# A change to a kernel

A Trainium2 kernel in Tile. Each change is traced through the code before it is run; then its result is given, and at the end why.

## The reference

~~~python
import numpy as np
def setup_inputs():
    batch, seq_len, d_model = (16, 2048, 256)
    return {'w': np.random.randn(d_model).astype(np.float32) * 0.1, 'u': np.random.randn(d_model).astype(np.float32), 'k': np.random.randn(batch, seq_len, d_model).astype(np.float32), 'v': np.random.randn(batch, seq_len, d_model).astype(np.float32)}
def reference(w: np.ndarray, u: np.ndarray, k: np.ndarray, v: np.ndarray) -> np.ndarray:
    batch, seq_len, d_model = k.shape
    output = np.zeros_like(v)
    for b in range(batch):
        aa = np.zeros(d_model, dtype=np.float32)
        bb = np.zeros(d_model, dtype=np.float32)
        pp = np.full(d_model, -1e+38, dtype=np.float32)
        for t in range(seq_len):
            kk = k[b, t, :].copy()
            vv = v[b, t, :].copy()
            ww = u + kk
            qq = np.maximum(pp, ww)
            e1 = np.exp(pp - qq)
            e2 = np.exp(ww - qq)
            output[b, t, :] = (e1 * aa + e2 * vv) / (e1 * bb + e2 + 1e-08)
            ww = pp - w + kk
            qq = np.maximum(ww, kk)
            e1 = np.exp(ww - qq)
            e2 = np.exp(kk - qq)
            aa = e1 * aa + e2 * vv
            bb = e1 * bb + e2
            pp = qq
    return output.astype(np.float32)
import numpy as _np_drawn
_drawn = setup_inputs
def setup_inputs():
    _np_drawn.random.seed(64133007)
    return _drawn()
~~~

## The kernel

This version passes the check below.

~~~python
from contextlib import ExitStack
import concourse.bass as bass
import concourse.tile as tile
from concourse import bass_utils, mybir
from concourse._compat import with_exitstack
F32 = mybir.dt.float32
F32R = mybir.dt.float32r
BF16 = mybir.dt.bfloat16
ALU = mybir.AluOpType
ACT = mybir.ActivationFunctionType
@with_exitstack
def kernel_body(
    ctx: ExitStack,
    tc: tile.TileContext,
    w: bass.AP,
    u: bass.AP,
    k: bass.AP,
    v: bass.AP,
    out: bass.AP,
):
    nc = tc.nc
    K = tc.keep_in_program_order
    PE, DVE, SC, POOL, SP = nc.tensor, nc.vector, nc.scalar, nc.gpsimd, nc.sync
    B, T, Dm = k.shape
    HS = 63
    TC = 2 * HS
    T0 = T % TC
    NST = T // TC
    D = 2 * Dm
    GB = T0
    NG = 3
    NH = NG * GB
    AHEAD = 5
    LAG = 9
    RS = 2.0 ** -43
    LNRS = 43 * 0.6931471805599453
    CAP = 68.0
    consts = ctx.enter_context(tc.tile_pool(name="consts", bufs=1))
    vpool = ctx.enter_context(tc.tile_pool(name="vpool", bufs=AHEAD + 1))
    ezpool = ctx.enter_context(tc.tile_pool(name="ezpool", bufs=6))
    rpool = ctx.enter_context(tc.tile_pool(name="rpool", bufs=3))
    opool = ctx.enter_context(tc.tile_pool(name="opool", bufs=3))
    small = ctx.enter_context(tc.tile_pool(name="small", bufs=2))
    tiny = ctx.enter_context(tc.tile_pool(name="tiny", bufs=1))
    psx = ctx.enter_context(tc.tile_pool(name="psx", bufs=1, space=bass.MemoryType.PSUM))
    psd = ctx.enter_context(tc.tile_pool(name="psd", bufs=1, space=bass.MemoryType.PSUM))
    psn = ctx.enter_context(tc.tile_pool(name="psn", bufs=1, space=bass.MemoryType.PSUM))
    pst = ctx.enter_context(tc.tile_pool(name="pst", bufs=1, space=bass.MemoryType.PSUM))
    K(SC.preload_act_table_set("natural_log_exp_and_others"))
    pairs = [("head", 0), ("head", 1)]
    for c in range(NST):
        for p in range(4):
            pairs.append((c, p))
    NP = len(pairs)
    kr_of, vr_of = {}, {}
    def is_head(n):
        return n < 2
    def tiles_of(n):
        return 1 if n == 1 else 2
    def head_view(x, g):
        b = 6 * g
        e = min(b + 6, B)
        return e - b, x[b:e, 0:T0, :].rearrange("n t d -> t n d")
    kms = [consts.tile([128, 4, Dm], F32R, tag=f"km{j}", name=f"km{j}") for j in range(AHEAD + 1)]
    def load(n):
        kr = kms[n % (AHEAD + 1)]
        vr = vpool.tile([128, 4, Dm], BF16, tag="vr", name="vr")
        kr_of[n], vr_of[n] = kr, vr
        if is_head(n):
            if n == 1:
                K(DVE.memset(kr[64:96, 0:2, :].bitcast(F32), 0.0))
                K(DVE.memset(vr[64:96, 0:2, :], 0.0))
            for t, x in ((kr, k), (vr, v)):
                for g in range(NG):
                    b = 6 * g + 4 * n
                    e = min(b + 2 * tiles_of(n), B)
                    if b < e:
                        K(POOL.dma_start(out=t[g * GB:(g + 1) * GB, 0:e - b, :],
                                         in_=x[b:e, 0:T0, :].rearrange("n t d -> t n d")))
        else:
            c, p = pairs[n]
            t0 = T0 + c * TC
            for t, x in ((kr, k), (vr, v)):
                K(POOL.dma_start(out=t[0:TC, :, :],
                                 in_=x[4 * p:4 * p + 4, t0:t0 + TC, :].rearrange("n t d -> t n d")))
    crow = opool.tile([128, 8, Dm], F32, tag="ot", name="crow")[:, 0:4, :]
    K(DVE.memset(crow[96:128], 0.0))
    for r, x in ((NH, w), (NH + 1, u), (TC, w), (TC + 1, u)):
        K(POOL.dma_start(out=crow[r:r + 1, :, :], in_=bass.AP(
            tensor=x.tensor, offset=x.offset, ap=[[0, 1], [0, 4], list(x.ap[0])])))
    for t in kms:
        K(DVE.tensor_copy(t[96:128, :, :], crow[96:128, :, :]))
    for n in range(AHEAD):
        load(n)
    M1 = consts.tile([128, 128], F32, tag="M1", name="M1")
    I1 = consts.tile([128, 128], F32, tag="I1", name="I1")
    cc = consts.tile([128, 8], F32, tag="cc", name="cc")
    GE, NE = ALU.is_ge, ALU.not_equal
    def select(ap, cmp, fill, base, cm, n, step):
        K(POOL.affine_select(out=ap, in_=ap, pattern=[[step, n]], compare_op=cmp,
                             fill=fill, base=base, channel_multiplier=cm))
    IO = consts.tile([128, 128], F32, tag="IO", name="IO")
    IOh = consts.tile([128, 128], F32, tag="IOh", name="IOh")
    K(POOL.memset(M1, -1.0))
    select(M1, GE, 0.0, -1, -1, 128, 1)
    K(POOL.memset(I1, 0.0))
    select(I1, NE, 1.0, 0, -1, 128, 1)
    K(POOL.memset(cc, 0.0))
    for j, r in enumerate((NH, NH + 1, TC, TC + 1)):
        select(cc[:, j:j + 1], NE, 1.0, r, -1, 1, 0)
    K(POOL.memset(cc[:, 4:5], 0.5))
    select(cc[:, 4:5], GE, 0.0, -HS, 1, 1, 0)
    select(cc[:, 4:5], GE, 0.0, TC - 1, -1, 1, 0)
    K(POOL.iota(IOh[:, 0:NH], pattern=[[0, NG], [1, GB]], base=0, channel_multiplier=0,
                allow_small_or_imprecise_dtypes=True))
    K(POOL.iota(IO[:, 0:TC], pattern=[[0, 2], [1, HS]], base=0, channel_multiplier=0,
                allow_small_or_imprecise_dtypes=True))
    def matrix(name, dt):
        return consts.tile([128, 128], dt, tag=name, name=name)
    def fill(ap, value):
        K(DVE.memset(ap.bitcast(F32) if ap.dtype == F32R else ap, value))
    def head_blocks(f):
        fill(f[0:GB, GB:NH], 0.0)
        fill(f[GB:2 * GB, 2 * GB:NH], 0.0)
    def step_matrices(name, rows, N, io):
        E, Z = matrix("NLE" + name, F32R), matrix("NLZ" + name, F32R)
        cw, cu = cc[:, rows:rows + 1], cc[:, rows + 1:rows + 2]
        K(DVE.scalar_tensor_tensor(E[:, 0:N], io[:, 0:N], cw, M1[:, 0:N], ALU.mult, ALU.add))
        K(DVE.scalar_tensor_tensor(Z[:, 0:N], I1[:, 0:N], cu, E[:, 0:N], ALU.add, ALU.add))
        K(DVE.tensor_scalar(E[:, 0:N], E[:, 0:N], cw, None, ALU.add))
        return E, Z
    NLEh, NLZh = step_matrices("h", 0, NH, IOh)
    for f in (NLEh, NLZh):
        head_blocks(f)
        fill(f[:, NH:128], 0.0)
    for g in range(NG):
        fill(NLEh[g * GB:(g + 1) * GB, NH + g:NH + g + 1], 0.5)
    K(DVE.tensor_single_scalar(NLEh[96:98, NH:NH + NG], cc[96:98, 0:1].broadcast_to([2, NG]),
                               -0.5 * GB, op=ALU.mult))
    def more_matrices():
        NLE, NLZ = step_matrices("", 2, TC, IO)
        for f in (NLE, NLZ):
            fill(f[0:HS, HS:TC], 0.0)
            fill(f[:, TC:128], 0.0)
        K(DVE.tensor_single_scalar(NLE[96:128, TC:128], cc[96:128, 2:3].broadcast_to([32, 2]),
                                   -0.5 * HS, op=ALU.mult))
        fill(NLE[0:HS, TC:TC + 1], 0.5)
        K(DVE.scalar_tensor_tensor(NLE[:, TC + 1:128], cc[:, 2:3], -0.5 * HS, cc[:, 4:5], ALU.mult, ALU.add))
        OHh = consts.tile([128, 256], BF16, tag="OHh", name="OHh")
        fill(OHh, 0.0)
        for g in range(NG):
            fill(OHh[g * GB:(g + 1) * GB, 128 + 3 * g:129 + 3 * g], 1.0)
        OH = consts.tile([128, 256], BF16, tag="OH", name="OH")
        fill(OH, 0.0)
        fill(OH[0:HS, 128:129], 1.0)
        fill(OH[:, 136:137], 1.0)
        fill(OH[0:HS, 136:137], 0.0)
        Id, IdN, Lh, LhN, Lf, LfN = [matrix(x, BF16) for x in ("Id", "IdN", "Lh", "LhN", "Lf", "LfN")]
        K(DVE.tensor_copy(Id, I1))
        K(DVE.tensor_single_scalar(IdN, I1, RS, op=ALU.mult))
        for t, s in ((Lh, 1.0), (LhN, RS)):
            K(DVE.tensor_single_scalar(t, M1, -s, op=ALU.mult))
            head_blocks(t)
            fill(t[:, NH:128], 0.0)
        Lx = matrix("Lx", F32)
        K(DVE.tensor_scalar(Lx, M1, -1.0, None, ALU.mult))
        fill(Lx[0:HS, HS:TC], 0.0)
        K(DVE.tensor_scalar(Lx[:, 0:HS], Lx[:, 0:HS], cc[:, 2:3], None, ALU.add))
        K(DVE.tensor_scalar(Lx[:, HS:TC], Lx[:, HS:TC], cc[:, 3:4], None, ALU.add))
        fill(Lx[:, TC:128], 0.0)
        K(DVE.tensor_copy(Lf, Lx))
        K(DVE.tensor_single_scalar(LfN, Lx, RS, op=ALU.mult))
        return NLE, NLZ, OHh, OH, Id, IdN, Lh, LhN, Lf, LfN
    EZ, X_of = {}, {}
    def logs(n):
        kr = NH + 2 if is_head(n) else 128
        X = psx.tile([128, 2, 2, D], F32, tag="X", name="X")
        km = kr_of.pop(n).rearrange("p (i n) d -> p i (n d)", i=2)
        for q, m in enumerate((NLEh, NLZh) if is_head(n) else (NLE, NLZ)):
            for i in range(tiles_of(n)):
                K(PE.matmul(X[:, q, i, :], m[0:kr, :], km[0:kr, i, :], start=True, stop=True))
        X_of[n] = X
    def ez_of(n):
        j = 2 * (n % 2)
        return EZ[n // 2][:, :, j:j + tiles_of(n), :]
    def exps(n):
        if n % 2 == 0:
            EZ[n // 2] = ezpool.tile([128, 4, 4, D], BF16, tag="ez", name="ez")
        i = tiles_of(n)
        K(SC.activation(ez_of(n)[:, 0:2], X_of.pop(n)[:, :, 0:i, :], ACT.Exp))
    def times_v(n):
        ez = ez_of(n)
        i = tiles_of(n)
        r = NH if is_head(n) else TC
        vb = vr_of.pop(n).rearrange("p (i n) d -> p i (n d)", i=2)
        K(DVE.tensor_mul(ez[0:r, 2:4], ez[0:r, 0:2],
                         vb[0:r, 0:i, :].unsqueeze(1).broadcast_to([r, 2, i, D])))
    TOT, SUMS, FAC = {}, {}, {}
    def step_of(n):
        return -1 if n < 2 else (n - 2) // 4
    def first_of(c):
        return 0 if c < 0 else 4 * c + 2
    def last_of(c):
        return 1 if c < 0 else 4 * c + 5
    def sums(n):
        c = step_of(n)
        head = c < 0
        if n == first_of(c):
            TOT[c] = pst.tile([128, D], F32, tag="tot", name="tot")
        r = NH if head else TC
        for i in range(tiles_of(n)):
            for q in range(2):
                row = 16 * q + (2 * n + i if head else 2 * ((n - 2) % 4) + i)
                oh = OHh if head else OH
                K(PE.matmul(TOT[c], oh[0:r, 128 - row:256 - row], ez_of(n)[0:r, 2 * q, i, :],
                            start=n == first_of(c) and i == 0 and q == 0,
                            stop=n == last_of(c) and i == tiles_of(n) - 1 and q == 1,
                            skip_group_check=True))
    def gather_factors(n):
        if n % 2 == 0:
            return
        c, G = step_of(n), n // 2
        head = c < 0
        if c not in FAC:
            FAC[c] = small.tile([64, 2, 64], BF16, tag="fac", name="fac")
        f = FAC[c]
        if head:
            for g in range(NG):
                e = min(3 * g + 3, 8)
                K(SP.dma_start(out=f[24 * g:8 * e, 0, :],
                               in_=EZ[G][NH + g:NH + g + 1, 0, 0:e - 3 * g, :].rearrange(
                                   "o i (x c) -> o (i x) c", c=64)))
        else:
            p = 32 * ((n - 2) % 4 // 2)
            for h in range(2):
                K(SP.dma_start(out=f[p:p + 32, h, :],
                               in_=EZ[G][TC + h:TC + h + 1, 0, :, :].rearrange("o i (x c) -> o (i x) c", c=64)))
    def copy_sums(c):
        ts = tiny.tile([32, D], F32, tag="ts", name="ts")
        K(DVE.tensor_copy(ts, TOT.pop(c)[0:32, :]))
        t = small.tile([64, 2, 2, 64], F32, tag="tsum", name="tsum")
        for h in range(1 if c < 0 else 2):
            for q in range(2):
                r = 16 * q + 8 * h
                K(SP.dma_start(out=t[:, h, q, :], in_=ts[r:r + 8, :].rearrange("r (x c) -> r x c", c=64)))
        SUMS[c] = t
    st = {}
    def state_logs(c):
        lf = tiny.tile([64, 2, 64], F32, tag="lf", name="lf")
        H = 1 if c < 0 else 2
        K(SC.activation(lf[:, 0:H, :], FAC.pop(c)[:, 0:H, :], ACT.Ln))
        st[c, "lf"] = lf
    def state_offsets(c):
        lf = st.pop((c, "lf"))
        S = small.tile([64, 3, 64], F32, tag="S", name="S")
        ex = tiny.tile([64, 4, 64], F32, tag="ex", name="ex")
        if c < 0:
            K(DVE.tensor_copy(S[:, 2, :], lf[:, 0, :]))
            K(DVE.scalar_tensor_tensor(ex[:, 2, :], S[:, 2, :], 0.0, lf[:, 0, :], ALU.max, ALU.subtract))
        else:
            K(DVE.tensor_copy(S[:, 0, :], st.pop((c - 1, "S"))[:, 2, :]))
            for h in range(2):
                K(DVE.scalar_tensor_tensor(S[:, h + 1, :], S[:, h, :], 0.0, lf[:, h, :], ALU.max, ALU.add))
            K(DVE.tensor_scalar(ex[:, 0:2, :], S[:, 1:3, :], -1.0, 0.0, ALU.mult, ALU.max))
            K(DVE.scalar_tensor_tensor(ex[:, 2:4, :], S[:, 1:3, :], 0.0, lf, ALU.max, ALU.subtract))
        st[c, "S"] = S
        st[c, "ex"] = ex
    def state_weights(c):
        g = tiny.tile([64, 4, 64], F32, tag="g", name="g")
        sl = slice(2, 3) if c < 0 else slice(0, 4)
        K(SC.activation(g[:, sl, :], st.pop((c, "ex"))[:, sl, :], ACT.Exp, scale=-2.0))
        st[c, "g"] = g
    AB = {}
    def state_chain(c):
        g, t = st.pop((c, "g")), SUMS.pop(c)
        nxt = small.tile([64, 2, 2, 64], F32, tag="AB", name="AB")
        if c < 0:
            K(POOL.tensor_mul(nxt[:, 0], t[:, 0], g[:, 2:3, :].broadcast_to([64, 2, 64])))
        else:
            cur = AB[c]
            tb = tiny.tile([64, 2, 2, 64], F32, tag="tb", name="tb")
            K(POOL.tensor_mul(tb, t, g[:, 2:4, :].unsqueeze(2).broadcast_to([64, 2, 2, 64])))
            for h in range(2):
                dst = cur[:, 1] if h == 0 else nxt[:, 0]
                da = tiny.tile([64, 2, 64], F32, tag=f"da{h}", name=f"da{h}")
                K(POOL.tensor_mul(da, cur[:, h], g[:, h:h + 1, :].broadcast_to([64, 2, 64])))
                K(POOL.tensor_add(dst, da, tb[:, h]))
        AB[c + 1] = nxt
    def inject_logs(c):
        y = tiny.tile([64, 2, 64], F32, tag="y", name="y")
        K(SC.activation(y, AB[c][:, :, 0, :], ACT.Ln, scale=RS))
        st[c, "y"] = y
    def inject_min(c):
        m = tiny.tile([64, 2, 64], F32, tag="m", name="m")
        K(DVE.tensor_scalar(m, st.pop((c, "y")), -0.5, 0.5 * (CAP - LNRS), ALU.mult, ALU.add))
        m2 = tiny.tile([64, 2, 64], F32, tag="m2", name="m2")
        K(DVE.scalar_tensor_tensor(m2, st[c, "S"][:, 0:2, :], 0.0, m, ALU.max, ALU.min))
        st[c, "m"] = m2
    def inject_weights(c):
        f = tiny.tile([64, 2, 64], F32, tag="phi", name="phi")
        K(SC.activation(f, st.pop((c, "m")), ACT.Exp, scale=2.0))
        st[c, "phi"] = f
    def inject(c):
        f = st.pop((c, "phi"))
        ab = small.tile([64, 2, 2, 64], BF16, tag="ab16", name="ab16")
        K(POOL.tensor_mul(ab, AB.pop(c), f.unsqueeze(2).broadcast_to([64, 2, 2, 64])))
        for j in range(2):
            for h in range(2):
                for q in range(2):
                    K(SP.dma_start(out=EZ[1 + 2 * c + j][TC + h:TC + h + 1, 2 * q, :, :].rearrange(
                                       "o i (x c) -> o (i x) c", c=64),
                                   in_=ab[32 * j:32 * j + 32, h, q, :]))
    DEN, RD, OT, NUM = {}, {}, {}, {}
    def den(n):
        rl, ri = (NH, NH) if is_head(n) else (128, TC)
        d = psd.tile([128, 2, D], F32, tag="den", name="den")
        for m, r, q in (((Lh if is_head(n) else Lf), rl, 0), (Id, ri, 1)):
            for i in range(tiles_of(n)):
                K(PE.matmul(d[:, i, :], m[0:r, :], ez_of(n)[0:r, q, i, :], start=q == 0, stop=q == 1,
                            skip_group_check=True))
        DEN[n] = d
    def recip(n):
        r = NH if is_head(n) else TC
        i = tiles_of(n)
        rd = rpool.tile([128, 2, D], F32, tag="rd", name="rd")
        K(SC.activation(rd[0:r, 0:i, :], DEN.pop(n)[0:r, 0:i, :], ACT.Ln, scale=RS))
        K(SC.activation(rd[0:r, 0:i, :], rd[0:r, 0:i, :], ACT.Exp, scale=-1.0))
        RD[n] = rd
    def num(n, i):
        if i >= tiles_of(n):
            return
        rl, ri = (NH, NH) if is_head(n) else (128, TC)
        d = psn.tile([128, D], F32, tag="num", name="num")
        for m, r, q in (((LhN if is_head(n) else LfN), rl, 2), (IdN, ri, 3)):
            K(PE.matmul(d, m[0:r, :], ez_of(n)[0:r, q, i, :], start=q == 2, stop=q == 3,
                        skip_group_check=True))
        NUM[n, i] = d
    def mult(n, i):
        if i >= tiles_of(n):
            return
        if n % 2 == 0 and i == 0:
            OT[n // 2] = opool.tile([128, 8, Dm], F32, tag="ot", name="ot")
        r = NH if is_head(n) else TC
        o = OT[n // 2].rearrange("p (i n) d -> p i (n d)", n=2)
        K(DVE.tensor_mul(o[0:r, 2 * (n % 2) + i, :], NUM.pop((n, i))[0:r, :], RD[n][0:r, i, :]))
    def store(n):
        RD.pop(n)
        if n % 2 == 0:
            return
        G = n // 2
        o = OT.pop(G)
        EZ.pop(G)
        if G == 0:
            for g in range(NG):
                nb, dst = head_view(out, g)
                K(POOL.dma_start(out=dst, in_=o[g * GB:(g + 1) * GB, 0:nb, :]))
        else:
            c, p = pairs[2 * G]
            t0 = T0 + c * TC
            K(POOL.dma_start(out=out[4 * p:4 * p + 8, t0:t0 + TC, :].rearrange("n t d -> t n d"),
                             in_=o[0:TC, :, :]))
    later = {}
    for c in range(-1, NST):
        s = last_of(c)
        work = [(s + 1, "sums", copy_sums), (s + 2, "exp", state_logs), (s + 2, "dve", state_offsets),
                (s + 2, "act", state_weights), (s + 3, "pool", state_chain)]
        if c >= 0:
            work += [(s + 3, "act", inject_logs), (s + 4, "first", inject_min),
                     (s + 4, "exp", inject_weights), (s + 4, "pool", inject)]
        for slot, where, f in work:
            later.setdefault((slot, where), []).append((f, c))
    def small_work(n, where):
        for f, c in later.pop((n, where), []):
            f(c)
    logs(0)
    NLE, NLZ, OHh, OH, Id, IdN, Lh, LhN, Lf, LfN = more_matrices()
    for n in range(NP + LAG + 1):
        q, qp = n - LAG, n - LAG - 1
        live, out_q, out_qp = n < NP, 0 <= q < NP, 0 <= qp < NP
        if n + AHEAD < NP:
            load(n + AHEAD)
        small_work(n, "first")
        if live:
            exps(n)
            gather_factors(n)
        small_work(n, "exp")
        if 0 < n <= NP:
            sums(n - 1)
        small_work(n, "sums")
        if out_qp:
            num(qp, 0)
        if out_q:
            den(q)
            recip(q)
        if out_qp:
            mult(qp, 0)
            num(qp, 1)
        small_work(n, "pool")
        if live:
            times_v(n)
        if out_qp:
            mult(qp, 1)
            store(qp)
        if n + 1 < NP:
            logs(n + 1)
        small_work(n, "dve")
        small_work(n, "act")
    assert not later
_INS = ['w', 'u', 'k', 'v']
_OUTS = [((16, 2048, 256), 'float32')]
def kernel(**inputs):
    import numpy as _np
    import concourse.bacc as _bacc
    import concourse.tile as _tile
    from concourse import mybir as _mybir
    from concourse.bass_utils import run_bass_kernel_spmd as _run
    nc = _bacc.Bacc("TRN2", target_bir_lowering=False, num_devices=1)
    arrays, args = {}, []
    for name in _INS:
        a = _np.ascontiguousarray(inputs[name])
        if a.dtype.kind in "iu":
            a = a.astype(_np.int64)
        arrays[f"in_{name}_dram"] = a
        args.append(nc.dram_tensor(f"in_{name}_dram", a.shape, _mybir.dt.from_np(a.dtype), kind="ExternalInput").ap())
    for i, (shape, dtype) in enumerate(_OUTS):
        dt = _mybir.dt.from_np(_np.dtype(dtype))
        args.append(nc.dram_tensor(f"out_{i}_dram", shape, dt, kind="ExternalOutput").ap())
    with _tile.TileContext(nc) as tc:
        kernel_body(tc, *args)
    r = _run(nc, [arrays], core_ids=[0])
    got = tuple(r.results[0][f"out_{i}_dram"] for i in range(len(_OUTS)))
    return got[0]
~~~

## The check

Each version is built for the chip and then run in the instruction-level simulator with its race detector on. The run must end, and the outputs must be finite and agree with the reference within bounds. A version can fail by a data race, a semaphore race, a deadlock, NaN or inf, wrong values, a read of memory that it has not written, or a refusal by the build. The simulator fills memory that was never written with NaN and refuses most reads of bytes that still belong to an earlier tile. Tile gives a tile its slot at its first write; tiles of one tag take their slots in the order in which the code first writes them, while other ready work may be reordered; a deadlock over slots is found when the kernel is built. The race detector takes semaphore waits and drains, with what follows from them, as order. Queue order serves between TensorE's matmuls and transposes, except in the row-tile case below; on another engine it does not order a compute instruction's write after an earlier compute instruction's read, whatever the distance. It also counts as data races, when nothing orders them, two engines on one PSUM bank and 32-partition quadrant, reads included; two matmuls from different row tiles of one tiling mode into one bank and quadrant; and two Pool instructions in which different Q7 cores both read or both write the same 16 partitions, the cores being counted from each operand's start partition. A wait on an engine's compute instruction covers its earlier compute instructions. Most reads of SBUF or PSUM bytes last written under another tensor's name are refused, padding included.

## Change 1, to the kernel above

~~~diff
--- before.py
+++ after.py
@@ -22,371 +22,279 @@
     K = tc.keep_in_program_order
     PE, DVE, SC, POOL, SP = nc.tensor, nc.vector, nc.scalar, nc.gpsimd, nc.sync
     B, T, Dm = k.shape
-    HS = 63
+    HS = 64
     TC = 2 * HS
-    T0 = T % TC
     NST = T // TC
     D = 2 * Dm
-    GB = T0
-    NG = 3
-    NH = NG * GB
-    AHEAD = 5
+    NP = 4 * NST
+    RING = 12
+    AHEAD = 6
     LAG = 9
-    RS = 2.0 ** -43
-    LNRS = 43 * 0.6931471805599453
-    CAP = 68.0
+    RS = 2.0 ** -20
+    CAP = 54.0
     consts = ctx.enter_context(tc.tile_pool(name="consts", bufs=1))
-    vpool = ctx.enter_context(tc.tile_pool(name="vpool", bufs=AHEAD + 1))
-    ezpool = ctx.enter_context(tc.tile_pool(name="ezpool", bufs=6))
-    rpool = ctx.enter_context(tc.tile_pool(name="rpool", bufs=3))
+    kpool = ctx.enter_context(tc.tile_pool(name="kpool", bufs=AHEAD))
+    vpool = ctx.enter_context(tc.tile_pool(name="vpool", bufs=6))
+    vbpool = ctx.enter_context(tc.tile_pool(name="vbpool", bufs=4))
+    rpool = ctx.enter_context(tc.tile_pool(name="rpool", bufs=2))
     opool = ctx.enter_context(tc.tile_pool(name="opool", bufs=3))
     small = ctx.enter_context(tc.tile_pool(name="small", bufs=2))
     tiny = ctx.enter_context(tc.tile_pool(name="tiny", bufs=1))
     psx = ctx.enter_context(tc.tile_pool(name="psx", bufs=1, space=bass.MemoryType.PSUM))
     psd = ctx.enter_context(tc.tile_pool(name="psd", bufs=1, space=bass.MemoryType.PSUM))
     psn = ctx.enter_context(tc.tile_pool(name="psn", bufs=1, space=bass.MemoryType.PSUM))
-    pst = ctx.enter_context(tc.tile_pool(name="pst", bufs=1, space=bass.MemoryType.PSUM))
+    psm = ctx.enter_context(tc.tile_pool(name="psm", bufs=1, space=bass.MemoryType.PSUM))
     K(SC.preload_act_table_set("natural_log_exp_and_others"))
-    pairs = [("head", 0), ("head", 1)]
-    for c in range(NST):
-        for p in range(4):
-            pairs.append((c, p))
-    NP = len(pairs)
-    kr_of, vr_of = {}, {}
-    def is_head(n):
-        return n < 2
-    def tiles_of(n):
-        return 1 if n == 1 else 2
-    def head_view(x, g):
-        b = 6 * g
-        e = min(b + 6, B)
-        return e - b, x[b:e, 0:T0, :].rearrange("n t d -> t n d")
-    kms = [consts.tile([128, 4, Dm], F32R, tag=f"km{j}", name=f"km{j}") for j in range(AHEAD + 1)]
-    def load(n):
-        kr = kms[n % (AHEAD + 1)]
-        vr = vpool.tile([128, 4, Dm], BF16, tag="vr", name="vr")
-        kr_of[n], vr_of[n] = kr, vr
-        if is_head(n):
-            if n == 1:
-                K(DVE.memset(kr[64:96, 0:2, :].bitcast(F32), 0.0))
-                K(DVE.memset(vr[64:96, 0:2, :], 0.0))
-            for t, x in ((kr, k), (vr, v)):
-                for g in range(NG):
-                    b = 6 * g + 4 * n
-                    e = min(b + 2 * tiles_of(n), B)
-                    if b < e:
-                        K(POOL.dma_start(out=t[g * GB:(g + 1) * GB, 0:e - b, :],
-                                         in_=x[b:e, 0:T0, :].rearrange("n t d -> t n d")))
+    kr_of, vr_of, VB = {}, {}, {}
+    def v_mode(n):
+        return "dve" if n < 8 or n % 2 == 0 else "dma"
+    def load(n, kq=None, vq=None):
+        c, p = divmod(n, 4)
+        src = [x[4 * p:4 * p + 4, c * TC:(c + 1) * TC, :].rearrange("n t d -> t n d") for x in (k, v)]
+        kr = kpool.tile([128, 4, Dm], F32, tag="kr", name="kr")
+        K((kq or POOL).dma_start(out=kr, in_=src[0]))
+        kr_of[n] = kr
+        if v_mode(n) == "dma":
+            vb = vbpool.tile([128, 4, Dm], BF16, tag="vb", name="vb")
+            K(POOL.dma_start(out=vb, in_=src[1]))
+            VB[n] = vb
         else:
-            c, p = pairs[n]
-            t0 = T0 + c * TC
-            for t, x in ((kr, k), (vr, v)):
-                K(POOL.dma_start(out=t[0:TC, :, :],
-                                 in_=x[4 * p:4 * p + 4, t0:t0 + TC, :].rearrange("n t d -> t n d")))
-    crow = opool.tile([128, 8, Dm], F32, tag="ot", name="crow")[:, 0:4, :]
-    K(DVE.memset(crow[96:128], 0.0))
-    for r, x in ((NH, w), (NH + 1, u), (TC, w), (TC + 1, u)):
-        K(POOL.dma_start(out=crow[r:r + 1, :, :], in_=bass.AP(
-            tensor=x.tensor, offset=x.offset, ap=[[0, 1], [0, 4], list(x.ap[0])])))
-    for t in kms:
-        K(DVE.tensor_copy(t[96:128, :, :], crow[96:128, :, :]))
-    for n in range(AHEAD):
-        load(n)
+            vr = vpool.tile([128, 4, Dm], F32, tag="vr", name="vr")
+            K((vq or POOL).dma_start(out=vr, in_=src[1]))
+            vr_of[n] = vr
+    wuf = consts.tile([128, 2, Dm], F32, tag="wuf", name="wuf")
+    K(DVE.memset(wuf, 0.0))
     M1 = consts.tile([128, 128], F32, tag="M1", name="M1")
     I1 = consts.tile([128, 128], F32, tag="I1", name="I1")
-    cc = consts.tile([128, 8], F32, tag="cc", name="cc")
+    K(DVE.memset(M1, -1.0))
+    K(DVE.memset(I1, 0.0))
+    load(0, SP, SC)
+    for r, x in ((0, w), (1, u)):
+        for g in range(4):
+            K((SP if r == 0 else SC).dma_start(out=wuf[32 * g + r:32 * g + r + 1, :, :], in_=bass.AP(
+                tensor=x.tensor, offset=x.offset, ap=[[0, 1], [0, 2], list(x.ap[0])])))
+    load(1, SP, SC)
     GE, NE = ALU.is_ge, ALU.not_equal
-    def select(ap, cmp, fill, base, cm, n, step):
-        K(POOL.affine_select(out=ap, in_=ap, pattern=[[step, n]], compare_op=cmp,
+    def select(ap, cmp, fill, base, cm, pattern):
+        K(POOL.affine_select(out=ap, in_=ap, pattern=pattern, compare_op=cmp,
                              fill=fill, base=base, channel_multiplier=cm))
-    IO = consts.tile([128, 128], F32, tag="IO", name="IO")
-    IOh = consts.tile([128, 128], F32, tag="IOh", name="IOh")
-    K(POOL.memset(M1, -1.0))
-    select(M1, GE, 0.0, -1, -1, 128, 1)
-    K(POOL.memset(I1, 0.0))
-    select(I1, NE, 1.0, 0, -1, 128, 1)
-    K(POOL.memset(cc, 0.0))
-    for j, r in enumerate((NH, NH + 1, TC, TC + 1)):
-        select(cc[:, j:j + 1], NE, 1.0, r, -1, 1, 0)
-    K(POOL.memset(cc[:, 4:5], 0.5))
-    select(cc[:, 4:5], GE, 0.0, -HS, 1, 1, 0)
-    select(cc[:, 4:5], GE, 0.0, TC - 1, -1, 1, 0)
-    K(POOL.iota(IOh[:, 0:NH], pattern=[[0, NG], [1, GB]], base=0, channel_multiplier=0,
-                allow_small_or_imprecise_dtypes=True))
-    K(POOL.iota(IO[:, 0:TC], pattern=[[0, 2], [1, HS]], base=0, channel_multiplier=0,
-                allow_small_or_imprecise_dtypes=True))
     def matrix(name, dt):
         return consts.tile([128, 128], dt, tag=name, name=name)
     def fill(ap, value):
         K(DVE.memset(ap.bitcast(F32) if ap.dtype == F32R else ap, value))
-    def head_blocks(f):
-        fill(f[0:GB, GB:NH], 0.0)
-        fill(f[GB:2 * GB, 2 * GB:NH], 0.0)
-    def step_matrices(name, rows, N, io):
-        E, Z = matrix("NLE" + name, F32R), matrix("NLZ" + name, F32R)
-        cw, cu = cc[:, rows:rows + 1], cc[:, rows + 1:rows + 2]
-        K(DVE.scalar_tensor_tensor(E[:, 0:N], io[:, 0:N], cw, M1[:, 0:N], ALU.mult, ALU.add))
-        K(DVE.scalar_tensor_tensor(Z[:, 0:N], I1[:, 0:N], cu, E[:, 0:N], ALU.add, ALU.add))
-        K(DVE.tensor_scalar(E[:, 0:N], E[:, 0:N], cw, None, ALU.add))
-        return E, Z
-    NLEh, NLZh = step_matrices("h", 0, NH, IOh)
-    for f in (NLEh, NLZh):
-        head_blocks(f)
-        fill(f[:, NH:128], 0.0)
-    for g in range(NG):
-        fill(NLEh[g * GB:(g + 1) * GB, NH + g:NH + g + 1], 0.5)
-    K(DVE.tensor_single_scalar(NLEh[96:98, NH:NH + NG], cc[96:98, 0:1].broadcast_to([2, NG]),
-                               -0.5 * GB, op=ALU.mult))
-    def more_matrices():
-        NLE, NLZ = step_matrices("", 2, TC, IO)
-        for f in (NLE, NLZ):
-            fill(f[0:HS, HS:TC], 0.0)
-            fill(f[:, TC:128], 0.0)
-        K(DVE.tensor_single_scalar(NLE[96:128, TC:128], cc[96:128, 2:3].broadcast_to([32, 2]),
-                                   -0.5 * HS, op=ALU.mult))
-        fill(NLE[0:HS, TC:TC + 1], 0.5)
-        K(DVE.scalar_tensor_tensor(NLE[:, TC + 1:128], cc[:, 2:3], -0.5 * HS, cc[:, 4:5], ALU.mult, ALU.add))
-        OHh = consts.tile([128, 256], BF16, tag="OHh", name="OHh")
-        fill(OHh, 0.0)
-        for g in range(NG):
-            fill(OHh[g * GB:(g + 1) * GB, 128 + 3 * g:129 + 3 * g], 1.0)
-        OH = consts.tile([128, 256], BF16, tag="OH", name="OH")
+    select(M1, GE, 0.0, -1, -1, [[1, 128]])
+    select(I1, NE, 1.0, 0, -1, [[1, 128]])
+    COf = matrix("COf", F32)
+    for h in range(2):
+        K(POOL.iota(COf[HS * h:HS * h + HS, :], pattern=[[0, 2], [1, HS]], base=-HS // 2 - h, channel_multiplier=0,
+                    allow_small_or_imprecise_dtypes=True))
+    for g in (2, 3):
+        select(COf, NE, 1.0, -32 * g - 1, 1, [[0, 128]])
+    load(2)
+    load(3)
+    NLE, NLZ, CO = matrix("NLE", F32R), matrix("NLZ", F32R), matrix("CO", F32R)
+    K(DVE.tensor_scalar(NLE, M1, 0.5, None, ALU.add))
+    for h in range(2):
+        fill(NLE[HS * h:HS * h + HS, HS * (1 - h):HS * (2 - h)], 0.0)
+    K(DVE.tensor_tensor(NLZ, NLE, I1, ALU.add))
+    WU = consts.tile([128, D], F32R, tag="WU", name="WU")
+    K(DVE.tensor_copy(WU, wuf.rearrange("p n d -> p (n d)")))
+    K(DVE.tensor_copy(CO, COf))
+    for n in range(4, AHEAD):
+        load(n)
+    mats = {}
+    def sum_matrices():
+        OH = consts.tile([128, 40], BF16, tag="OH", name="OH")
         fill(OH, 0.0)
-        fill(OH[0:HS, 128:129], 1.0)
-        fill(OH[:, 136:137], 1.0)
-        fill(OH[0:HS, 136:137], 0.0)
-        Id, IdN, Lh, LhN, Lf, LfN = [matrix(x, BF16) for x in ("Id", "IdN", "Lh", "LhN", "Lf", "LfN")]
-        K(DVE.tensor_copy(Id, I1))
-        K(DVE.tensor_single_scalar(IdN, I1, RS, op=ALU.mult))
-        for t, s in ((Lh, 1.0), (LhN, RS)):
-            K(DVE.tensor_single_scalar(t, M1, -s, op=ALU.mult))
-            head_blocks(t)
-            fill(t[:, NH:128], 0.0)
+        for h in range(2):
+            fill(OH[HS * h:HS * h + HS, 8 + h:9 + h], 1.0)
+            fill(OH[HS * h:HS * h + 1, 16 + h:17 + h], 1.0)
+        Sel = consts.tile([128, 3, 2, 4, 2], F32, tag="Sel", name="Sel")
+        fill(Sel, 0.0)
+        for j, r in ((0, 64), (1, 0), (2, 8)):
+            select(Sel[:, j], NE, 1.0, -r, 1, [[-1, 2], [-2, 4], [-32, 2]])
+        mats["OH"], mats["Sel"] = OH, Sel.rearrange("p a h c i -> p (a h) (c i)")
+    def out_matrices():
         Lx = matrix("Lx", F32)
-        K(DVE.tensor_scalar(Lx, M1, -1.0, None, ALU.mult))
-        fill(Lx[0:HS, HS:TC], 0.0)
-        K(DVE.tensor_scalar(Lx[:, 0:HS], Lx[:, 0:HS], cc[:, 2:3], None, ALU.add))
-        K(DVE.tensor_scalar(Lx[:, HS:TC], Lx[:, HS:TC], cc[:, 3:4], None, ALU.add))
-        fill(Lx[:, TC:128], 0.0)
-        K(DVE.tensor_copy(Lf, Lx))
-        K(DVE.tensor_single_scalar(LfN, Lx, RS, op=ALU.mult))
-        return NLE, NLZ, OHh, OH, Id, IdN, Lh, LhN, Lf, LfN
-    EZ, X_of = {}, {}
+        K(DVE.tensor_single_scalar(Lx, M1, -1.0, op=ALU.mult))
+        for h in range(2):
+            select(Lx, NE, 1.0, -(HS * h + HS - 1), 1, [[0, 128]])
+        for h in range(2):
+            fill(Lx[HS * h:HS * h + HS, HS * (1 - h):HS * (2 - h)], 0.0)
+        for name, x, s in (("Id", I1, 1.0), ("IdN", I1, RS), ("L", Lx, 1.0), ("LN", Lx, RS)):
+            t = matrix(name, BF16)
+            K(DVE.tensor_single_scalar(t, x, s, op=ALU.mult))
+            mats[name] = t
+    EZR = consts.tile([128, 4, RING, 2, D], BF16, tag="EZR", name="EZR")
+    KM, X_of = {}, {}
+    def ez(n):
+        return EZR[:, :, n % RING]
+    def round_k(n):
+        km = consts.tile([128, 4, Dm], F32R, tag=f"km{n % 2}", name="km") if n < 2 else KM[n - 2]
+        K(DVE.tensor_copy(km, kr_of.pop(n)))
+        KM[n] = km
     def logs(n):
-        kr = NH + 2 if is_head(n) else 128
         X = psx.tile([128, 2, 2, D], F32, tag="X", name="X")
-        km = kr_of.pop(n).rearrange("p (i n) d -> p i (n d)", i=2)
-        for q, m in enumerate((NLEh, NLZh) if is_head(n) else (NLE, NLZ)):
-            for i in range(tiles_of(n)):
-                K(PE.matmul(X[:, q, i, :], m[0:kr, :], km[0:kr, i, :], start=True, stop=True))
+        km = KM[n].rearrange("p (i n) d -> p i (n d)", i=2)
+        for q in range(2):
+            for i in range(2):
+                g = 32 * (2 * q + i)
+                K(PE.matmul(X[:, q, i, :], CO[g:g + 1 + q, :], WU[g:g + 1 + q, :], start=True, stop=False,
+                            tile_position=(g, 0), skip_group_check=True))
+        for q, m in enumerate((NLE, NLZ)):
+            for i in range(2):
+                K(PE.matmul(X[:, q, i, :], m, km[:, i, :], start=False, stop=True, skip_group_check=True))
         X_of[n] = X
-    def ez_of(n):
-        j = 2 * (n % 2)
-        return EZ[n // 2][:, :, j:j + tiles_of(n), :]
     def exps(n):
-        if n % 2 == 0:
-            EZ[n // 2] = ezpool.tile([128, 4, 4, D], BF16, tag="ez", name="ez")
-        i = tiles_of(n)
-        K(SC.activation(ez_of(n)[:, 0:2], X_of.pop(n)[:, :, 0:i, :], ACT.Exp))
+        K(SC.activation(ez(n)[:, 0:2], X_of.pop(n), ACT.Exp))
+    def cast_v(n):
+        mode = v_mode(n)
+        if mode == "dma":
+            return
+        vb = vbpool.tile([128, 4, Dm], BF16, tag="vb", name="vb")
+        vr = vr_of.pop(n)
+        if mode == "act":
+            K(SC.activation(vb, vr, ACT.Copy))
+        elif mode == "pool":
+            K(POOL.tensor_copy(vb, vr))
+        else:
+            K(DVE.tensor_copy(vb, vr))
+        VB[n] = vb
     def times_v(n):
-        ez = ez_of(n)
-        i = tiles_of(n)
-        r = NH if is_head(n) else TC
-        vb = vr_of.pop(n).rearrange("p (i n) d -> p i (n d)", i=2)
-        K(DVE.tensor_mul(ez[0:r, 2:4], ez[0:r, 0:2],
-                         vb[0:r, 0:i, :].unsqueeze(1).broadcast_to([r, 2, i, D])))
-    TOT, SUMS, FAC = {}, {}, {}
-    def step_of(n):
-        return -1 if n < 2 else (n - 2) // 4
-    def first_of(c):
-        return 0 if c < 0 else 4 * c + 2
-    def last_of(c):
-        return 1 if c < 0 else 4 * c + 5
-    def sums(n):
-        c = step_of(n)
-        head = c < 0
-        if n == first_of(c):
-            TOT[c] = pst.tile([128, D], F32, tag="tot", name="tot")
-        r = NH if head else TC
-        for i in range(tiles_of(n)):
-            for q in range(2):
-                row = 16 * q + (2 * n + i if head else 2 * ((n - 2) % 4) + i)
-                oh = OHh if head else OH
-                K(PE.matmul(TOT[c], oh[0:r, 128 - row:256 - row], ez_of(n)[0:r, 2 * q, i, :],
-                            start=n == first_of(c) and i == 0 and q == 0,
-                            stop=n == last_of(c) and i == tiles_of(n) - 1 and q == 1,
-                            skip_group_check=True))
-    def gather_factors(n):
-        if n % 2 == 0:
-            return
-        c, G = step_of(n), n // 2
-        head = c < 0
-        if c not in FAC:
-            FAC[c] = small.tile([64, 2, 64], BF16, tag="fac", name="fac")
-        f = FAC[c]
-        if head:
-            for g in range(NG):
-                e = min(3 * g + 3, 8)
-                K(SP.dma_start(out=f[24 * g:8 * e, 0, :],
-                               in_=EZ[G][NH + g:NH + g + 1, 0, 0:e - 3 * g, :].rearrange(
-                                   "o i (x c) -> o (i x) c", c=64)))
-        else:
-            p = 32 * ((n - 2) % 4 // 2)
+        vb = VB.pop(n).rearrange("p (i n) d -> p i (n d)", i=2)
+        K(DVE.tensor_mul(ez(n)[:, 2:4], ez(n)[:, 0:2], vb.unsqueeze(1).broadcast_to([128, 2, 2, D])))
+    st = {}
+    LL = consts.tile([128, 2, 2 * NST + 2, 32], F32, tag="LL", name="LL")
+    A_of = [consts.tile([128, 8, 32], F32, tag=f"A{j}", name=f"A{j}") for j in range(2)]
+    AB_of = [consts.tile([128, 2, 2, 32], F32, tag=f"AB{j}", name=f"AB{j}") for j in range(2)]
+    CB_of = [consts.tile([128, 4, 128], BF16, tag=f"CB{j}", name=f"CB{j}") for j in range(2)]
+    def state_start():
+        for t in CB_of:
+            K(DVE.memset(t, 0.0))
+        K(DVE.memset(LL[:, 1, 1:2, :], 0.0))
+        K(DVE.memset(A_of[1][:, 5:6, :], 100.0))
+        K(DVE.memset(AB_of[0][:, :, 0, :], 0.0))
+    def sums(c):
+        t = psm.tile([128, D], F32, tag="misc", name="tot")
+        for p in range(4):
+            for j in range(4):
+                q, i = divmod(j, 2)
+                K(PE.matmul(t[32 * j:32 * j + 32, :], mats["OH"][:, 8 - 2 * p:40 - 2 * p],
+                            ez(4 * c + p)[:, 2 * q, i, :], start=p == 0, stop=p == 3,
+                            tile_position=(0, 32 * j), skip_group_check=True))
+        st[c, "tot"] = t
+    def copy_sums(c):
+        ts = tiny.tile([128, D], F32, tag="ts", name="ts")
+        K(DVE.tensor_copy(ts, st.pop((c, "tot"))))
+        st[c, "ts"] = ts
+    def turn(c):
+        TS = psm.tile([128, 6, 4, 8], F32, tag="misc", name="TS")
+        ts = st.pop((c, "ts"))
+        for b in range(4):
+            K(PE.matmul(TS[:, :, b, :], ts[:, 128 * b:128 * b + 128], mats["Sel"], start=True, stop=True,
+                        skip_group_check=True))
+        st[c, "TS"] = TS.rearrange("p a b m -> p a (b m)")
+    def state_logs(c):
+        K(SC.activation(LL[:, :, 2 * c + 2:2 * c + 4, :],
+                        st[c, "TS"][:, 2:6, :].rearrange("p (a h) x -> p a h x", a=2), ACT.Ln))
+    def state_offsets(c):
+        A, last = A_of[c % 2], A_of[(c + 1) % 2]
+        nF = tiny.tile([128, 2, 32], F32, tag="nF", name="nF")
+        K(DVE.scalar_tensor_tensor(nF, LL[:, 1, 2 * c + 1:2 * c + 3, :], -1.0, LL[:, 1, 2 * c + 2:2 * c + 4, :],
+                                   ALU.mult, ALU.subtract))
+        for h in range(2):
+            K(DVE.tensor_add(A[:, 6 + h, :], last[:, 5, :] if h == 0 else A[:, 4, :], nF[:, h, :]))
+            K(DVE.scalar_tensor_tensor(A[:, 4 + h, :], LL[:, 0, 2 * c + 2 + h, :], -1.0, A[:, 6 + h, :],
+                                       ALU.mult, ALU.min))
+        K(DVE.tensor_sub(A[:, 0:2, :], A[:, 4:6, :], A[:, 6:8, :]))
+        K(DVE.tensor_scalar(A[:, 2:4, :], A[:, 6:8, :], -1.0, CAP, ALU.mult, ALU.min))
+    def state_weights(c):
+        G = tiny.tile([128, 6, 32], F32, tag="G", name="G")
+        K(SC.activation(G, A_of[c % 2][:, 0:6, :], ACT.Exp))
+        st[c, "G"] = G
+    def state_chain(c):
+        G, TS = st.pop((c, "G")), st.pop((c, "TS"))
+        AB, nxt = AB_of[c % 2], AB_of[(c + 1) % 2]
+        tb = tiny.tile([128, 2, 2, 32], F32, tag="tb", name="tb")
+        K(DVE.tensor_mul(tb, TS[:, 0:4, :].rearrange("p (a h) x -> p a h x", a=2),
+                         G[:, 4:6, :].unsqueeze(1).broadcast_to([128, 2, 2, 32])))
+        for h in range(2):
+            x = tiny.tile([128, 2, 32], F32, tag="x", name="x")
+            K(DVE.tensor_mul(x, AB[:, :, h, :], G[:, h, :].unsqueeze(1).broadcast_to([128, 2, 32])))
+            K(DVE.tensor_add(AB[:, :, 1, :] if h == 0 else nxt[:, :, 0, :], x, tb[:, :, h, :]))
+        CB = CB_of[c % 2]
+        K(DVE.tensor_mul(bass.AP(tensor=CB.tensor, offset=CB.offset, ap=[list(CB.ap[0]), [64, 2], [32, 2], [129, 4], [4, 8]]),
+                         AB.rearrange("p a h (b m) -> p a h b m", b=4),
+                         G[:, 2:4, :].rearrange("p h (b m) -> p h b m", b=4).unsqueeze(1).broadcast_to([128, 2, 2, 4, 8])))
+    def turn_back(c):
+        CT = psm.tile([128, 128], F32, tag="misc", name="CT")
+        for b in range(4):
+            K(PE.matmul(CT, CB_of[c % 2][:, b, :], mats["Id"], start=b == 0, stop=b == 3, skip_group_check=True))
+        st[c, "CT"] = CT
+    def inject(c):
+        cb = small.tile([128, 128], BF16, tag="cb", name="cb")
+        K(DVE.tensor_copy(cb, st.pop((c, "CT"))))
+        r0 = 4 * c % RING
+        for q in range(2):
             for h in range(2):
-                K(SP.dma_start(out=f[p:p + 32, h, :],
-                               in_=EZ[G][TC + h:TC + h + 1, 0, :, :].rearrange("o i (x c) -> o (i x) c", c=64)))
-    def copy_sums(c):
-        ts = tiny.tile([32, D], F32, tag="ts", name="ts")
-        K(DVE.tensor_copy(ts, TOT.pop(c)[0:32, :]))
-        t = small.tile([64, 2, 2, 64], F32, tag="tsum", name="tsum")
-        for h in range(1 if c < 0 else 2):
-            for q in range(2):
-                r = 16 * q + 8 * h
-                K(SP.dma_start(out=t[:, h, q, :], in_=ts[r:r + 8, :].rearrange("r (x c) -> r x c", c=64)))
-        SUMS[c] = t
-    st = {}
-    def state_logs(c):
-        lf = tiny.tile([64, 2, 64], F32, tag="lf", name="lf")
-        H = 1 if c < 0 else 2
-        K(SC.activation(lf[:, 0:H, :], FAC.pop(c)[:, 0:H, :], ACT.Ln))
-        st[c, "lf"] = lf
-    def state_offsets(c):
-        lf = st.pop((c, "lf"))
-        S = small.tile([64, 3, 64], F32, tag="S", name="S")
-        ex = tiny.tile([64, 4, 64], F32, tag="ex", name="ex")
-        if c < 0:
-            K(DVE.tensor_copy(S[:, 2, :], lf[:, 0, :]))
-            K(DVE.scalar_tensor_tensor(ex[:, 2, :], S[:, 2, :], 0.0, lf[:, 0, :], ALU.max, ALU.subtract))
-        else:
-            K(DVE.tensor_copy(S[:, 0, :], st.pop((c - 1, "S"))[:, 2, :]))
-            for h in range(2):
-                K(DVE.scalar_tensor_tensor(S[:, h + 1, :], S[:, h, :], 0.0, lf[:, h, :], ALU.max, ALU.add))
-            K(DVE.tensor_scalar(ex[:, 0:2, :], S[:, 1:3, :], -1.0, 0.0, ALU.mult, ALU.max))
-            K(DVE.scalar_tensor_tensor(ex[:, 2:4, :], S[:, 1:3, :], 0.0, lf, ALU.max, ALU.subtract))
-        st[c, "S"] = S
-        st[c, "ex"] = ex
-    def state_weights(c):
-        g = tiny.tile([64, 4, 64], F32, tag="g", name="g")
-        sl = slice(2, 3) if c < 0 else slice(0, 4)
-        K(SC.activation(g[:, sl, :], st.pop((c, "ex"))[:, sl, :], ACT.Exp, scale=-2.0))
-        st[c, "g"] = g
-    AB = {}
-    def state_chain(c):
-        g, t = st.pop((c, "g")), SUMS.pop(c)
-        nxt = small.tile([64, 2, 2, 64], F32, tag="AB", name="AB")
-        if c < 0:
-            K(POOL.tensor_mul(nxt[:, 0], t[:, 0], g[:, 2:3, :].broadcast_to([64, 2, 64])))
-        else:
-            cur = AB[c]
-            tb = tiny.tile([64, 2, 2, 64], F32, tag="tb", name="tb")
-            K(POOL.tensor_mul(tb, t, g[:, 2:4, :].unsqueeze(2).broadcast_to([64, 2, 2, 64])))
-            for h in range(2):
-                dst = cur[:, 1] if h == 0 else nxt[:, 0]
-                da = tiny.tile([64, 2, 64], F32, tag=f"da{h}", name=f"da{h}")
-                K(POOL.tensor_mul(da, cur[:, h], g[:, h:h + 1, :].broadcast_to([64, 2, 64])))
-                K(POOL.tensor_add(dst, da, tb[:, h]))
-        AB[c + 1] = nxt
-    def inject_logs(c):
-        y = tiny.tile([64, 2, 64], F32, tag="y", name="y")
-        K(SC.activation(y, AB[c][:, :, 0, :], ACT.Ln, scale=RS))
-        st[c, "y"] = y
-    def inject_min(c):
-        m = tiny.tile([64, 2, 64], F32, tag="m", name="m")
-        K(DVE.tensor_scalar(m, st.pop((c, "y")), -0.5, 0.5 * (CAP - LNRS), ALU.mult, ALU.add))
-        m2 = tiny.tile([64, 2, 64], F32, tag="m2", name="m2")
-        K(DVE.scalar_tensor_tensor(m2, st[c, "S"][:, 0:2, :], 0.0, m, ALU.max, ALU.min))
-        st[c, "m"] = m2
-    def inject_weights(c):
-        f = tiny.tile([64, 2, 64], F32, tag="phi", name="phi")
-        K(SC.activation(f, st.pop((c, "m")), ACT.Exp, scale=2.0))
-        st[c, "phi"] = f
-    def inject(c):
-        f = st.pop((c, "phi"))
-        ab = small.tile([64, 2, 2, 64], BF16, tag="ab16", name="ab16")
-        K(POOL.tensor_mul(ab, AB.pop(c), f.unsqueeze(2).broadcast_to([64, 2, 2, 64])))
-        for j in range(2):
-            for h in range(2):
-                for q in range(2):
-                    K(SP.dma_start(out=EZ[1 + 2 * c + j][TC + h:TC + h + 1, 2 * q, :, :].rearrange(
-                                       "o i (x c) -> o (i x) c", c=64),
-                                   in_=ab[32 * j:32 * j + 32, h, q, :]))
-    DEN, RD, OT, NUM = {}, {}, {}, {}
+                r, x = HS * h + HS - 1, 32 * (2 * q + h)
+                K(SP.dma_start(
+                    out=EZR[r:r + 1, 2 * (1 - q), r0:r0 + 4, :, :].rearrange("o p i (b x) -> o (p i b) x", b=4),
+                    in_=cb[x:x + 32, :]))
+    DEN, RD, NUM, OT = {}, {}, {}, {}
     def den(n):
-        rl, ri = (NH, NH) if is_head(n) else (128, TC)
         d = psd.tile([128, 2, D], F32, tag="den", name="den")
-        for m, r, q in (((Lh if is_head(n) else Lf), rl, 0), (Id, ri, 1)):
-            for i in range(tiles_of(n)):
-                K(PE.matmul(d[:, i, :], m[0:r, :], ez_of(n)[0:r, q, i, :], start=q == 0, stop=q == 1,
+        for m, q in (("L", 0), ("Id", 1)):
+            for i in range(2):
+                K(PE.matmul(d[:, i, :], mats[m], ez(n)[:, q, i, :], start=q == 0, stop=q == 1,
                             skip_group_check=True))
         DEN[n] = d
     def recip(n):
-        r = NH if is_head(n) else TC
-        i = tiles_of(n)
         rd = rpool.tile([128, 2, D], F32, tag="rd", name="rd")
-        K(SC.activation(rd[0:r, 0:i, :], DEN.pop(n)[0:r, 0:i, :], ACT.Ln, scale=RS))
-        K(SC.activation(rd[0:r, 0:i, :], rd[0:r, 0:i, :], ACT.Exp, scale=-1.0))
+        K(SC.activation(rd, DEN.pop(n), ACT.Ln, scale=RS))
+        K(SC.activation(rd, rd, ACT.Exp, scale=-1.0))
         RD[n] = rd
     def num(n, i):
-        if i >= tiles_of(n):
-            return
-        rl, ri = (NH, NH) if is_head(n) else (128, TC)
         d = psn.tile([128, D], F32, tag="num", name="num")
-        for m, r, q in (((LhN if is_head(n) else LfN), rl, 2), (IdN, ri, 3)):
-            K(PE.matmul(d, m[0:r, :], ez_of(n)[0:r, q, i, :], start=q == 2, stop=q == 3,
-                        skip_group_check=True))
+        for m, q in (("LN", 2), ("IdN", 3)):
+            K(PE.matmul(d, mats[m], ez(n)[:, q, i, :], start=q == 2, stop=q == 3, skip_group_check=True))
         NUM[n, i] = d
     def mult(n, i):
-        if i >= tiles_of(n):
-            return
-        if n % 2 == 0 and i == 0:
-            OT[n // 2] = opool.tile([128, 8, Dm], F32, tag="ot", name="ot")
-        r = NH if is_head(n) else TC
-        o = OT[n // 2].rearrange("p (i n) d -> p i (n d)", n=2)
-        K(DVE.tensor_mul(o[0:r, 2 * (n % 2) + i, :], NUM.pop((n, i))[0:r, :], RD[n][0:r, i, :]))
+        if i == 0:
+            OT[n] = opool.tile([128, 4, Dm], F32, tag="ot", name="ot")
+        o = OT[n].rearrange("p (i n) d -> p i (n d)", i=2)
+        K(DVE.tensor_mul(o[:, i, :], NUM.pop((n, i)), RD[n][:, i, :]))
     def store(n):
         RD.pop(n)
-        if n % 2 == 0:
-            return
-        G = n // 2
-        o = OT.pop(G)
-        EZ.pop(G)
-        if G == 0:
-            for g in range(NG):
-                nb, dst = head_view(out, g)
-                K(POOL.dma_start(out=dst, in_=o[g * GB:(g + 1) * GB, 0:nb, :]))
-        else:
-            c, p = pairs[2 * G]
-            t0 = T0 + c * TC
-            K(POOL.dma_start(out=out[4 * p:4 * p + 8, t0:t0 + TC, :].rearrange("n t d -> t n d"),
-                             in_=o[0:TC, :, :]))
+        c, p = divmod(n, 4)
+        K(POOL.dma_start(out=out[4 * p:4 * p + 4, c * TC:(c + 1) * TC, :].rearrange("n t d -> t n d"),
+                         in_=OT.pop(n)))
     later = {}
-    for c in range(-1, NST):
-        s = last_of(c)
-        work = [(s + 1, "sums", copy_sums), (s + 2, "exp", state_logs), (s + 2, "dve", state_offsets),
-                (s + 2, "act", state_weights), (s + 3, "pool", state_chain)]
-        if c >= 0:
-            work += [(s + 3, "act", inject_logs), (s + 4, "first", inject_min),
-                     (s + 4, "exp", inject_weights), (s + 4, "pool", inject)]
-        for slot, where, f in work:
+    for c in range(NST):
+        s = 4 * c + 3
+        for slot, where, f in ((s + 1, "pe", sums), (s + 1, "dve", copy_sums),
+                               (s + 2, "pe0", turn), (s + 2, "act", state_logs), (s + 2, "dve", state_offsets),
+                               (s + 3, "act", state_weights), (s + 3, "dve", state_chain),
+                               (s + 4, "pe0", turn_back), (s + 4, "dve0", inject)):
             later.setdefault((slot, where), []).append((f, c))
     def small_work(n, where):
         for f, c in later.pop((n, where), []):
             f(c)
+    round_k(0)
     logs(0)
-    NLE, NLZ, OHh, OH, Id, IdN, Lh, LhN, Lf, LfN = more_matrices()
-    for n in range(NP + LAG + 1):
+    state_start()
+    cast_v(0)
+    round_k(1)
+    for n in range(NP + LAG + 2):
         q, qp = n - LAG, n - LAG - 1
         live, out_q, out_qp = n < NP, 0 <= q < NP, 0 <= qp < NP
         if n + AHEAD < NP:
             load(n + AHEAD)
-        small_work(n, "first")
         if live:
             exps(n)
-            gather_factors(n)
-        small_work(n, "exp")
-        if 0 < n <= NP:
-            sums(n - 1)
-        small_work(n, "sums")
+        small_work(n, "pe0")
+        small_work(n, "act")
+        small_work(n, "dve0")
         if out_qp:
             num(qp, 0)
         if out_q:
@@ -395,16 +303,23 @@
         if out_qp:
             mult(qp, 0)
             num(qp, 1)
-        small_work(n, "pool")
-        if live:
-            times_v(n)
+        if n + 1 < NP:
+            logs(n + 1)
+        if n + 2 < NP:
+            round_k(n + 2)
         if out_qp:
             mult(qp, 1)
             store(qp)
+        if live:
+            times_v(n)
         if n + 1 < NP:
-            logs(n + 1)
+            cast_v(n + 1)
+        if n == 1:
+            sum_matrices()
+        if n == 3:
+            out_matrices()
+        small_work(n, "pe")
         small_work(n, "dve")
-        small_work(n, "act")
     assert not later
 _INS = ['w', 'u', 'k', 'v']
 _OUTS = [((16, 2048, 256), 'float32')]
~~~

### Trace

1. The diff, hunk by hunk.
- Constants: HS=64, TC=128, NST=16, NP=64, RING=12, AHEAD=6, RS=2^-20, CAP=54; the head path is gone.
- Pools: new kpool, vbpool, psm; vpool now fp32; ezpool becomes the fixed ring `EZR`.
- load: k as fp32, v as fp32 or cast by DMA; `wuf`, `COf`, `CO`, `WU`, `NLE`, `NLZ`, `OH`, `Sel`, `Lx`.
- logs: four row-tiled matmuls plus four full matmuls into X.
- The state chain moves to VectorE through PSUM tag "misc" (tot, TS, CT).
- den, num, mult and store use the full 128 rows; the main loop is reordered.

2. SBUF bytes per partition.
- EZR 4·12·2·512·2 = 98304.
- kpool 6·4096 = 24576; vpool 24576; vbpool 4·2048 = 8192; rpool 8192; opool 12288.
- km0, km1 8192; wuf and WU 4096; M1, I1, COf, NLE, NLZ, CO, Lx 3584; four bf16 matrices 1024.
- OH 80; Sel 192; LL 2·34·32·4 = 8704; A 2048; AB 1024; CB 2048; cb 512.
- tiny: 2048+256+768+512+256 = 3840.
- Running sum: 98304, 176128 after the pools, 193024 after the matrices, 207120 after CB, 211472 in all.
- The Trainium skill, "SBUF — State Buffer", gives about 208 KiB usable, 212992 bytes. About 1.5 KB remains, and the padding of OH is a few bytes. It fits, tightly.

3. PSUM. X takes 4 banks, den 2, num 1, and misc 1 (the largest of 2048, 768, 512 bytes). The total is 8.

4. Row tiles in logs. Is there a bank conflict? `tile_position=(g, 0)` with g = 0, 32, 64, 96 writes `X[:, q, i, :]`, which is bank 2q+i, so each row tile has its own bank. Operands `CO[g:...]` and `WU[g:...]` start at g, matching the position. The next matmuls, with K=128, are in another tiling mode and add onto bits set on all 128 partitions. Earlier 32-row writes to each bank came from the same g. No conflict found.

5. Values in logs. The reference has pp ≥ kk, so each step scales the state by exp(k−w) and adds (v,1).
- NLE[s,t] is −0.5 for s<t and +0.5 for s≥t, inside a half.
- The CO row is t−32 for q=0 (rows 0 and 32) and t−33 for q=1 (rows 64 and 96). Rows 65 and 97 are set to 1 and pick u from `wuf` row 32g+1.
- With F = sum(k) − 64w and P_t = prefix − t·w: E_t = F/2 − P_t and Z_t = u + k_t + E_t − w = u + F/2 − P_t + (k_t − w).
- Required ratio: term s in the state before t is exp(P_t − P_{s+1}), against exp(u+k_t). Scaling by exp(C − P_t) gives E_s = C − P_{s+1}, Z_t = u + k_t + C − P_t.
- The code's row p=s counts +0.5 in column s, so E_s = F/2 − P_s, whereas C − P_{s+1} would need −k_s.

6. Resolving step 5. The passing code has E = −prefix over s<t + (t+1)w and Z = E + k + u − w, the same E–Z relation. Rechecking the reference: after ww = pp−w+kk, pp grows by k−w, and the new term carries exp(kk) in absolute terms (aa·e^pp). So the true state A = aa·e^pp follows A' = A·e^(k−w) + v·e^k when unnormalised. Term s before t is exp(k_s + P_t − P_{s+1}) = exp(P_t − P_s + w). Dividing by exp(P_t + w − C) gives E_s = C − P_s and Z_t = u + k_t − w + C − P_t. This matches the code with C = F/2, and step 5's doubt falls. A carried state a = A/e^w enters with weight e^(F/2), and the end state is e^F·a + e^(F/2)·tot.

7. sums. For p, the lhsT columns are OH[8−2p+m]. Half sums land at m = 2p+h, first rows at m = 8+2p+h, in quadrant j = 2q+i.
- Each quadrant has its own `start=p == 0`. The Trainium skill, "PSUM — Partial Sum Buffer", says groups in different quadrants are independent.
- The first-row value is e^(F/2 − 0) = e^(F/2).
- Sel picks partition r + h + 2c + 32i: r=64 gives the EV sums, r=0 the E sums, r=8 gives e^(F/2).
- turn: four `start=True` single matmuls write disjoint strided columns. Bits are cleared but data is kept. M = 128 columns b of (n d), and m = (p, i).

8. State arithmetic. Let f = F/2.
- nF_h = −(f_prev + f_h). The stored state is ã = A-form relative to tot: a_next = e^(f)(e^(f)a + tot). With S = a_next/e^f, S' = e^(f_prev+f)·S + tot, and the injected value is e^(f_prev+f)·S.
- The normaliser is A4 = min(−ln totE, A6), with A6 = last − (f_prev+f). AB = S·e^(last).
- The chain is AB' = AB·e^(A4−A6) + tot·e^(A4) = e^(A4)·S'. Correct.
- The injection is AB·e^(min(−A6, 54)). Correct.
- Index 2c+1 at c=0 is set by `LL[:, 1, 1:2, :]`; `A_of[1][:,5]`=100; AB0 = 0. G2 = e^(−100+..) times 0 gives 0. `AB[:,:,1]` is written at h=0 before its read at h=1.

9. Range. A half's sum of k has σ=8, and 64w has σ 6.4. Exponents stay within roughly ±45, and e^54 with AB ≤ 2 is finite. After scaling by 2^-20, the Ln input lies between about e^-60 and e^40. The Trainium skill does not say what the simulator's Ln range is. The raw `state_logs` inputs lie within e^±45, near 2^64 in the tail: a small risk.

10. CB and inject.
- The access pattern offset is 64a + 32h + 129b + 4m, which is block b, column 64a+32h+4m+b. The maximum is 64+32+387+28 = 511, in bounds. It has four free dims. Other entries stay zero from the memset.
- CT rows are (a,h,m,b), accumulated over b. a=0 is EV and goes to slot 2·(1−0) = 2. The order "(p i b)" matches 4m+b.
- r0 cycles 0, 4, 8, inside RING.
- Rows 63 and 127 of E/EV are overwritten after sums has read them. Lx rows 63 and 127 become all ones within their half, and the strict triangle never used them.

11. Timing in program order, c=0.
- sums runs at n=4, after times_v(3) and `sum_matrices` (n=1). `Id` is built at n=3.
- inject runs at n=7; den(0) runs at n=9.
- The last reads of ez(0) are num(0,·) at n=10, and exps(12) overwrites it at n=12.
- misc order: tot (n=4), copied n=4; TS (5), released 6; CT (7), released 7; tot (8). No cycle.
- Last trip, c=15: inject at n=67, den(60) at 69.

12. Slots. kr(n) is loaded at n−6 and read at n−2. With km ring n%2, round_k(n+2) follows logs(n) and logs(n+1). For vb, vb(9) is loaded at n=3, while vb(4) is written later and vb(3) is live. At most three DMA tiles and two cast tiles coincide. At n=9: vb(15) is loaded while 9, 11 and 13 are live, making 4. cast_v(10) follows times_v(9), which frees one. At n=10, 10, 11, 13, 15 are live, and times_v(10) frees one. At n=11 the load of 17 makes 4 again. Four buffers suffice exactly.

13. Weighing. No certain fault was found. The riskiest new access is the row-tiled group in logs, closed by `X[:, q, i, :]` giving each g its own bank. Residual risks are the tight SBUF, the Ln range and the operand rules for fp32r tiles. The forecast is a pass.

Verdict before the run: it passes the check (chance of passing: 62 in 100).

### Result

The version passed the check. It also gave the right result on a Trainium2 chip.

## Why change 1 passed

A near version deadlocked:

~~~text
DeadlockException: Deadlock detected!
Tile vr_232 (needed by I-233, InstDMACopy from kernel.py::63) is waiting for a slot of tag 'vr' (without tag= or offset=, a tile's tag is its name) of pool 'vpool' (bufs=4); all of that tag's slots are held by vr_147, vr_151, vr_179, vr_197.
If the tiles on a line above must be live at the same time, raise bufs= for their tag or give some of them another tag.
  line 343, in kernel: with _tile.TileContext(nc) as tc:
~~~

From that version to this one (the hunks that bear on the fault; 4 others are left out):

~~~diff
--- before.py
+++ after.py
@@ -35,6 +35,6 @@
     consts = ctx.enter_context(tc.tile_pool(name="consts", bufs=1))
     kpool = ctx.enter_context(tc.tile_pool(name="kpool", bufs=AHEAD))
-    vpool = ctx.enter_context(tc.tile_pool(name="vpool", bufs=4))
-    vbpool = ctx.enter_context(tc.tile_pool(name="vbpool", bufs=5))
+    vpool = ctx.enter_context(tc.tile_pool(name="vpool", bufs=6))
+    vbpool = ctx.enter_context(tc.tile_pool(name="vbpool", bufs=4))
     rpool = ctx.enter_context(tc.tile_pool(name="rpool", bufs=2))
     opool = ctx.enter_context(tc.tile_pool(name="opool", bufs=3))
~~~

It holds at the `vr` slots. `v_mode` returns "dve" for every n < 8 and for even n, so loads 0 to 8 each take a `vr` tile, freed only by `cast_v`. In program order six are live: 0–5 before the loop, then 1–6, 2–7 and 3–8. `tc.tile_pool(name="vpool", bufs=6)` covers that, since each slot is freed by a cast written earlier than the load that needs it.

The near version had `bufs=4`. Its message shows vr_232 waiting while vr_147, vr_151, vr_179 and vr_197 hold the tag, likely load 8 behind loads 4 to 7. The likely cycle, which the message does not spell out: load 8's DMA, issued at n=2, needs `cast_v(4)` to free a slot. That cast first writes a `vb` tile, and tiles of one tag are first written in code order, so it follows load 9's `vb` DMA, issued earlier at n=3. That DMA stands behind load 8 on the Pool queue under `K`.

The rule comes from the message and Tile's slot order, the counts from the code. Tile found the deadlock while building, so no program reached a chip. `vbpool` at `bufs=4` meets its peak exactly: 9, 11, 13, 15 at n=9. `vpool` with five slots: not run.

The trace in hindsight. The forecast was right. Steps 2, 4, 8 and 12 carried it, but step 12 never counted `vr`, the tag on which the near version deadlocked; its peak in program order is six against `bufs=6`.

Step 12, "At most three DMA tiles and two cast tiles coincide", is false: four DMA tiles coincide at n=9, and at most one cast tile is live. Step 5, "adds (v,1)", is false, and so is the "Required ratio" drawn from it: the term carries exp(k), as step 6 corrected. Step 9, "AB ≤ 2", is no bound: both e^(A4−A6) and tot·e^(A4) are at most 1, so the E half can grow by up to 1 with each half-chunk, and the EV half also scales with |v|. Step 9's ranges were estimates.

The passes settle the SBUF fit (211472 bytes recounted), the fp32r operands, and the Ln range for these inputs.

To carry over. When a change adds a staging tag that is loaded ahead and freed by a later cast, count its live tiles in program order from the prologue on, against `bufs`. Check too whether the freeing instruction first writes a tag whose order puts it behind a DMA queued after the waiting load.
